# A change to a kernel

A Trainium2 kernel in raw Bass. Each change is traced through the code before it is run; then its result is given, and at the end why.

## The inputs

From the reference program:

~~~python
D_MODEL = 1024
BATCH = 1
SEQ = 256
DEPTH = 2
DEC_BATCH = 8
DEC_SEQ = 8
PAST_LEN = 256
PAGE_SIZE = 128
N_EVEN = (DEPTH + 1) // 2
N_ODD = DEPTH // 2
A_HEADS = 8
A_KV_HEADS = 2
A_HEAD_DIM = D_MODEL // 16
A_WIDTH = A_HEADS * A_HEAD_DIM
ROT_DIM = A_HEAD_DIM // 4
ROPE_THETA = 500000.0
IDX_HEADS = 4
IDX_DIM = A_HEAD_DIM
TOPK_MAX = 256
Q_BLOCK = 128
RET_HEADS = 4
RET_HEAD_DIM = D_MODEL // 8
RET_WIDTH = RET_HEADS * RET_HEAD_DIM
RET_THETA = 10000.0
RET_CHUNK = 128
D_RNN = D_MODEL
RG_BLOCKS = 8
RG_BLOCK_W = D_RNN // RG_BLOCKS
CONV_W = 4
RG_C = 8.0
D_FF = 128 * ((8 * D_MODEL // 3 + 127) // 128)
EPS = 1e-6
N_MOD = 9
EVEN_SIZES = (A_WIDTH, A_KV_HEADS * A_HEAD_DIM, A_KV_HEADS * A_HEAD_DIM, IDX_HEADS * IDX_DIM, IDX_HEADS, IDX_DIM,
              RET_WIDTH, RET_WIDTH, RET_WIDTH, RET_WIDTH)
P_EVEN = sum(EVEN_SIZES)
kernel_name = 'hybrid_dsa_retention_rglru_step'
~~~

The reference program's inputs, by name, type and shape:

~~~text
x_prompt: float32 [1, 256, 1024]
x_sample: float32 [8, 8, 1024]
cache_k: float32 [1, 20, 128, 2, 64]
cache_v: float32 [1, 20, 128, 2, 64]
cache_kidx: float32 [1, 20, 128, 64]
state_ret: float32 [1, 8, 4, 128, 128]
state_conv: float32 [1, 8, 3, 1024]
state_rglru: float32 [1, 8, 1024]
page_table: int32 [8, 2]
c_prompt: float32 [1, 1024]
c_sample: float32 [8, 1024]
w_ada: float32 [2, 1024, 9216]
b_ada: float32 [2, 9216]
g_pre: float32 [2, 3, 1024]
g_post: float32 [2, 3, 1024]
w_ffn_gate: float32 [2, 2, 1024, 2816]
w_ffn_up: float32 [2, 2, 1024, 2816]
w_ffn_down: float32 [2, 2, 2816, 1024]
w_in_even: float32 [1, 1024, 3140]
w_out_even: float32 [1, 1024, 1024]
w_in_odd: float32 [1, 1024, 2048]
w_out_odd: float32 [1, 1024, 1024]
conv_w: float32 [1, 4, 1024]
conv_b: float32 [1, 1024]
w_rg_a: float32 [1, 8, 128, 128]
b_rg_a: float32 [1, 1024]
w_rg_x: float32 [1, 8, 128, 128]
b_rg_x: float32 [1, 1024]
rg_lambda: float32 [1, 1024]
~~~

## The kernel

This version passes the check below. Parts that the changes do not touch are left out, as marked.

~~~python
from contextlib import ExitStack
import numpy as np
import concourse.bass as bass
from concourse import mybir
P = 128
F32 = mybir.dt.float32
F32R = mybir.dt.float32r
I32 = mybir.dt.int32
ALU = mybir.AluOpType
ACT = mybir.ActivationFunctionType
AX = mybir.AxisListType.X
D = 1024
KC = D // P
# ... lines 14 to 33 left out
NR = NH // NKV
NIH = 4
RH = 4
# ... lines 37 to 41 left out
LN_G = [float(np.log1p(-(2.0 ** (-5.0 - h)))) for h in range(RH)]
# ... lines 43 to 49 left out
B_RQK = 10
B_RV, B_RG = 18, 22
EVEN_BLOCKS = 26
EVEN_IN_TILES = EVEN_BLOCKS // 2
OUT_TILES = KC // 2
ODD_IN_TILES = KC
W_BASE = {}
_n = 0
for _stage, _count in (("gate0", FC), ("down0", 2 * KC), ("even_in", EVEN_IN_TILES),
                       ("even_out", OUT_TILES), ("gate1", FC), ("down1", 2 * KC),
                       ("gate2", FC), ("down2", 2 * KC), ("odd_in", ODD_IN_TILES),
                       ("odd_out", OUT_TILES), ("gate3", FC), ("down3", 2 * KC)):
    W_BASE[_stage] = _n
# ... lines 63 to 67 left out
def into(stage, others=0):
    return [(stage, "root", EXTRA), (stage, "spread", KC - EXTRA + others)]
ADA_PLAN += into("even_in")
LENT = 8
ADA_PLAN += [("attention", h, LENT) for h in range(RH - 1)]
ADA_PLAN += [("attention", RH - 1, LENT // 2), ("attention", RH, LENT // 2)]
ADA_PLAN += into("gate1", 2)
ADA_PLAN += [("gate1", 9, 6)]
# ... lines 76 to 79 left out
ADA_PLAN += into("gate3")
# ... lines 81 to 90 left out
ADA_TURNS = {("front", 1): [0], ("front", 2): [1], ("gate0", 8): [2], ("gate0", 16): [3], ("down0", 2): [4],
             ("attention", 0): [5, 6, 7, 8, 9], ("gate1", 0): [10], ("gate1", 13): [11], ("gate2", 0): [12],
             ("gate2", 13): [13], ("odd_tail", 0): [14], ("odd_out", 0): [15, 16], ("gate3", 0): [17]}
# ... lines 94 to 96 left out
EXTRA_STAGES = ("even_in", "gate1", "gate2", "odd_in", "gate3")
EXTRA_AT = {p: (stage, q) for stage in EXTRA_STAGES for q, p in enumerate(ADA_PIECES[stage, "root"])}
A_RANK = {p: r for r, p in enumerate(p for p in range(KC * A_UNITS)
                                     if p not in EXTRA_AT and p not in set(pieces_of("attention")))}
A_HELD = {r: p for p, r in A_RANK.items()}
EVEN_OUT_ORDER = [4, 5, 6, 7, 0, 1, 2, 3]
CR = 2
TN = 107
TC = (0, TN, TOK - TN)
NTC = len(TC)
# ... lines 107 to 114 left out
    def wait(self, at=None):
# ... lines 116 to 128 left out
def build(nc, t):
    with ExitStack() as ctx:
# ... lines 131 to 182 left out
        ry3 = sb("ry3", [TN, NTC])
# ... lines 184 to 186 left out
        eps = sb("eps", [P, 1])
        warm = sb("warm", [P, 1])
# ... lines 189 to 224 left out
        proj = pb("proj", [P, EVEN_BLOCKS, TOK])
# ... lines 226 to 243 left out
        qdec = pb("qdec", [P, RH, P + STOK])
        dec_p = pb("dec_p", [P, RH, P])
        dec_s = pb("dec_s", [STOK, RH, STOK])
        kdec = pb("kdec", [P, 2, RH])
# ... lines 248 to 276 left out
        w_split = sem("w_split")
# ... lines 278 to 318 left out
        PREP = {"gate0": 0, "even_in": 1, "even_out": 2, "gate1": 3, "gate2": 4, "odd_in": 5,
                "odd_out": 6, "gate3": 7}
        PNORM = {"gate0": 0, "even_in": 1, "gate1": 2, "gate2": 3, "odd_in": 4, "gate3": 5}
# ... lines 322 to 345 left out
        B_YSUM, B_MOMENTS, B_RY, B_RX = 2, 3, 6, 5
# ... lines 347 to 349 left out
        def y_stat(stage):
            return 2 * SUB[stage] + 2
# ... lines 352 to 377 left out
        orec_ready, orstd_ready = sem("orec_ready"), sem("orstd_ready")
        o_ready = sem("o_ready")
# ... lines 380 to 384 left out
        RQ = [B_RQK + 2 * h for h in range(RH)]
        RK = [B_RQK + 2 * h + 1 for h in range(RH)]
        CHUNKS = ((0, P), (P, P), (PTOK, STOK))
        UNITS = [("p", qt, j) for qt in range(2) for j in range(NR)] + [("s", bh, 0) for bh in range(2)]
        N_PU = 2 * NR
        def unit_keys(u):
            kind, a, _ = UNITS[u]
            return P * (a + 1) if kind == "p" else KEYS_S
        def unit_chunks(u):
            nk = unit_keys(u)
            return [(c, min(P, nk - P * c)) for c in range(-(-nk // P))]
        def logit_banks(u):
            nk = unit_keys(u)
            if UNITS[u][0] == "p":
                return ps[:, 4:6, 0:nk]
            first = 4 if u == N_PU else 0
            return ps[:, first:first + 2, 0:nk]
        def lent(q):
            cols = slice(1024 * (q % 2), 1024 * (q % 2 + 1))
            return w_raw[:, q // 2, cols] if q < 4 else (lent_hi, lent_lo)[q // 2 - 2][:, cols]
        def low_ahead(gp, stage, h):
# ... lines 406 to 411 stand in the diff
            ada_load(gp, ADA_PIECES[stage, "spread"][loaded:])
            extra_load(gp, stage)
            low_ahead(gp, stage, 0)
            for k in range(2, KC):
                samples(gp, stage, k)
        def extra_load(gp, stage):
            if stage == "gate1":
                gp.wait_ge(xn_ready, 8 * (PREP["even_out"] + 1))
                gp.wait_ge(kvo_stored, 16 * 3)
            else:
                gp.wait_ge(w_used, CR + XN_LAST[stage])
            for q, p in enumerate(ADA_PIECES[stage, "root"]):
                gp.dma_start(extra_slot(stage, q), row(t["ada"], p)).then_inc(ex_landed[q], 16)
        def extra_slot(stage, q):
            return (ex_out if stage == "gate1" else ex_xn)[:, q, :]
        XN_LAST = {"even_in": W_BASE["gate0"] + FC, "gate2": W_BASE["gate1"] + FC, "odd_in": W_BASE["gate2"] + FC,
                   "gate3": W_BASE["odd_in"] + ODD_IN_TILES}
# ... lines 429 to 440 left out
        def gp_even(gp):
# ... lines 442 to 450 left out
            for h in range(RH):
# ... lines 452 to 456 left out
                if h == 0:
                    gp.dma_start(t["k_o"], proj[:, B_K, :]).then_inc(kvo_stored, 16)
                    gp.dma_start(t["v_o"], proj[:, B_V, :]).then_inc(kvo_stored, 16)
                    gp.dma_start(t["ki_o"], proj[0:HD, B_KI, :]).then_inc(kvo_stored, 16)
                else:
                    store_states(gp, h - 1)
            store_states(gp, RH - 1)
# ... lines 464 to 479 left out
        def pe_even(pe, three_passes, w_half, two_tiles, ada_pieces, ada_transpose):
            base = W_BASE["even_in"]
            def rotate(b, r):
                pe.wait_ge(p_evac, PB + b + 1)
                pe.wait_ge(rope_done, CR + r - 1)
                pe.matmul(ps[:, 4 + r % 2, 0:TOK], perm[:, :], proj[:, b, :], start=True, stop=True)\
# ... lines 486 to 493 left out
            def value_columns():
                pe.wait_ge(p_evac, PB + B_WI + 1)
                for c, (c0, n) in enumerate(CHUNKS):
                    pe.transpose(ps[0:n, 6, P * c:P * (c + 1)], proj[:, B_V, c0:c0 + n], ident[:, :])
                    last = pe.transpose(ps[0:n, 6, 3 * P + NIH * c:3 * P + NIH * (c + 1)],
                                        proj[0:NIH, B_WI, c0:c0 + n], ident[0:NIH, 0:NIH])
                last.then_inc(vw_tr, 1)
            def index_prompt(qt, heads, bank):
                for x_, h in enumerate(heads):
# ... lines 503 to 506 left out
                    last = pe.matmul(ps[:, bank, nk * x_:nk * (x_ + 1)], proj[rows, B_QI + h // 2, P * qt:P * (qt + 1)],
                                     proj[rows, B_KI, 0:nk], start=True, stop=True)
# ... lines 509 to 512 left out
            def index_samples(bh):
                for b4 in range(4):
# ... lines 515 to 518 left out
                    last = pe.matmul(ps[rows, 6 + bh, PAST:KEYS_S], qb, proj[:, B_KI, PTOK:TOK], start=True, stop=True)
# ... lines 520 to 562 left out
            def spread(h):
                rq, rk, rv = proj[:, RQ[h], :], proj[:, RK[h], :], proj[:, B_RV + h, :]
                if h:
                    pe.wait_ge(st_ready, h)
                    pe.wait_ge(s2_ready, h)
                for bank, src, done in ((0, rk, tr_k), (1, rv, tr_v)):
                    for c, (c0, n) in enumerate(CHUNKS):
                        last = pe.transpose(ps[0:n, bank, c * P:(c + 1) * P], src[:, c0:c0 + n], ident[:, :])
                    last = pe.matmul(ps[STOK:P, bank, 2 * P:3 * P], src[:, PTOK:TOK], ident[:, :], start=True,
                                     stop=True)
                    last.then_inc(done, 1)
                for c in range(2):
                    pe.matmul(ps[:, 2, c * P:(c + 1) * P], rk[:, c * P:(c + 1) * P], rq[:, c * P:(c + 1) * P],
                              start=True, stop=True)
                pe.matmul(ps[0:STOK, 2, PTOK:TOK], rk[:, PTOK:TOK], rq[:, PTOK:TOK], start=True, stop=True)\
                  .then_inc(att_done, 1)
            def head_stat(h):
                pe.wait_ge(osq_ready, h + 1)
                pe.matmul(ps[:, 3, 0:TOK], ones_h[:, :], proj[:, RQ[h], :], start=True, stop=True)\
# ... lines 582 to 610 left out
            def logits(u):
# ... lines 612 to 615 left out
                elif u == N_PU:
                    pe.wait_ge(lg_ready, u)
                elif u == N_PU + 1:
                    pe.wait_ge(rep_ready, 1)
                for g in range(NKV):
                    rows = slice(HD * g, HD * (g + 1))
                    if kind == "p":
                        last = pe.matmul(out_[:, g, :], proj[rows, B_Q + j, P * a:P * (a + 1)],
                                         proj[rows, B_K, 0:unit_keys(u)], start=True, stop=True)
                        continue
                    for b4 in range(4):
# ... lines 627 to 630 left out
                        last = pe.matmul(out_[out, g, PAST:KEYS_S], qb, proj[rows, B_K, PTOK:TOK],
                                         start=True, stop=True)
                last.then_inc(lg_done, 1)
            def turn(u):
# ... lines 635 to 637 left out
                if u == N_PU:
                    pe.wait_ge(s2_ready, RH)
# ... lines 640 to 645 left out
            def weigh(u):
                kind, a, j = UNITS[u]
                pe.wait_ge(pt_ready, u + 1)
                if u:
                    pe.wait_ge(pv_out, min(u, N_PU))
# ... lines 651 to 675 left out
            for h in range(RH):
                spread(h)
# ... lines 678 to 683 left out
                if h < RH - 1:
                    pe.wait_ge(lg_ready, 2 * h + 2)
                    ada_pieces("attention", h)
                    turn(2 * h + 1)
                    pe.wait_ge(row_ready, 7 + h)
                    logits(2 * h + 2)
                else:
                    pe.wait_ge(bias_ready, 3)
                    pe.wait_ge(st_ready, RH)
                    for bh in range(2):
                        last = pe.matmul(ps[:, bh, 0:KEYS_S], rep_s[:, bh, :], bias_s[:, :], start=True, stop=True)
                    last.then_inc(rep_done, 1)
                    turn(N_PU - 1)
                    logits(N_PU)
                weigh(2 * h + 1)
            logits(N_PU + 1)
            head_stat(RH - 1)
            pe.wait_ge(lg_ready, N_PU + 1)
            ada_pieces("attention", RH - 1)
            turn(N_PU)
            ada_pieces("attention", RH)
# ... lines 705 to 711 stand in the diff
                if t_:
                    split_w(base + t_ + 1, (base + j + 1) % 2)
                for h in range(2):
                    if h == 0:
                        act.wait_ge(half_used, t_ + 1)
                    else:
                        act.wait_ge(w_used, CR + base + t_ + 1)
                    if B_RQK <= b < B_RQK + 8:
                        act.wait_ge(rope_done, CR + b + h - 3)
                        for to, of in ((0, HD), (HD, 0)):
                            last = act.activation(rope_b[to:to + HD, h, :], ps[of:of + HD, 2 * j + h, 0:TOK], kinds[h][0],
                                                  scale=kinds[h][1])
                        last.then_inc(crossed, 1)
                    act.activation(proj[:, b + h, :], ps[:, 2 * j + h, 0:TOK], kinds[h][0], scale=kinds[h][1])\
                       .then_inc(p_evac, 1)
            ada_copy(5)
            plain = (ACT.Copy, 1.0)
            key = (ACT.Copy, float(np.float32(P ** -0.5)))
            for b in range(0, EVEN_BLOCKS, 2):
                kinds = ((plain, key) if B_RQK <= b < B_RQK + 8 else
# ... lines 732 to 748 left out
            def spread(h):
                act.wait_ge(tr_k, h + 1)
                if h:
                    act.wait_ge(kvs_done, h)
                act.activation(kt[:, 0:2, :], ps[:, 0, 0:2 * P].rearrange("p (c n) -> p c n", c=2), ACT.Copy,
                               scale=kdec[:, 0, h:h + 1])
                act.activation(kt[:, 2, :], ps[:, 0, 2 * P:3 * P], ACT.Copy,
                               scale=kdec[:, 1, h:h + 1]).then_inc(kt_ready, 1)
# ... lines 757 to 776 left out
            act.activation(warm[:, :], eps[:, :], ACT.Exp)
            for h in range(RH):
                spread(h)
                exponents(2 * h)
                act.wait_ge(kv_done, h + 1)
                if h:
                    act.wait_ge(s2_ready, h)
                act.activation(s1[:, :], ps[:, 2, 0:P], ACT.Copy).then_inc(s1_ready, 1)
                turned(2 * h)
                exponents(2 * h + 1)
                act.wait_ge(o_done, h + 1)
                act.activation(f[:, 4 + h, :], ps[:, 3, 0:TOK], ACT.Copy)
                act.activation(proj[:, RQ[h], :], ps[:, 3, 0:TOK], ACT.Square).then_inc(osq_ready, 1)
                if h < RH - 1:
                    ada_copy(6 + h)
                else:
                    act.wait_ge(rep_done, 1)
                    act.activation(bias_r[:, :, :], ps[:, 0:2, 0:KEYS_S], ACT.Copy).then_inc(rep_ready, 1)
# ... lines 795 to 811 stand in the diff
            if x_ >= 2:
                act.wait_ge(relu_used, x_ - 1)
            bank, width = ((7, 4 * P), (6, 4 * P), (7, 4 * P), (6, KEYS_S), (7, KEYS_S))[x_]
            act.activation(relu[:, x_ % 2, 0:width], ps[:, bank, 0:width], ACT.Relu, scale=HD ** -0.5)\
               .then_inc(relu_ready, 1)
        def dve_even(dve, steps, split_w, softplus, ada_bias):
            base = W_BASE["even_in"]
            def rotate_halves(b, par):
                dve.wait_ge(p_evac, PB + b + 1)
                src = proj[:, b, :]
                dve.wait_ge(crossed, b - B_RQK + 1)
                steps.did(dve.tensor_tensor(rope_b[:, par, :], rope_b[:, par, :], ropet[:, 3, :], ALU.mult))
                steps.did(dve.tensor_tensor(src, src, ropet[:, 2, :], ALU.mult))
                steps.wait()
                dve.tensor_tensor(src, src, rope_b[:, par, :], ALU.add).then_inc(rope_done, 1)
            def rotate(b, r, par, kind):
                dve.wait_ge(p_evac, PB + b + 1)
                src = proj[:, b, :]
# ... lines 830 to 846 left out
            def score(qt, x_, heads):
                nk = P * (qt + 1)
                dve.wait_ge(relu_ready, x_ + 1)
                for y_, h in enumerate(heads):
# ... lines 851 to 860 left out
            for b in range(0, EVEN_BLOCKS, 2):
                if b != 8:
                    n = base + b // 2 + (2 if b < 8 else 1)
                    split_w(n, n % 2)
# ... lines 865 to 869 left out
                if b == 8:
# ... lines 871 to 874 left out
                    for r in range(NR):
                        dve.tensor_copy(qsm[:, :, r, :], tokens(proj[:, B_Q + r, PTOK:TOK]))
                    for s in range(2):
                        rows = slice(HD * s, HD * (s + 1))
                        for c in range(2):
                            last = dve.tensor_copy(qiz[rows, :, 2 * s + c, :], tokens(proj[rows, B_QI + c, PTOK:TOK]))
# ... lines 881 to 891 left out
                if B_RQK <= b < B_RQK + 8:
# ... lines 893 to 924 left out
            def spread(h):
                dve.wait_ge(tr_v, h + 1)
                if h:
                    dve.wait_ge(o_done, h)
                dve.tensor_copy(vt[:, 0:2, :], ps[:, 1, 0:2 * P].rearrange("p (c n) -> p c n", c=2))
                dve.tensor_copy(vt[:, 2, :], ps[:, 1, 2 * P:3 * P]).then_inc(vt_ready, 1)
                dve.tensor_tensor(qd[:, :], proj[:, RQ[h], P:2 * P], qdec[:, h, 0:P], ALU.mult)
                dve.tensor_tensor(qz[:, :].rearrange("p (b w) -> p b w", b=NB)[:, :, 0:NT],
                                  tokens(proj[:, RQ[h], PTOK:TOK]), tokens(qdec[:, h, P:P + STOK]), ALU.mult)\
                   .then_inc(qd_ready, 1)
                dve.wait_ge(att_done, h + 1)
                dve.tensor_tensor(am[:, :, :], ps[:, 2, 0:2 * P].rearrange("p (c n) -> p c n", c=2),
                                  dec_p[:, h, :].unsqueeze(1).to_broadcast([P, 2, P]), ALU.mult)
                dve.tensor_tensor(am_s[:, :], ps[0:STOK, 2, PTOK:TOK], dec_s[:, h, :], ALU.mult)\
                   .then_inc(am_ready, 1)
            def variance(h):
                dve.wait_ge(ostat_done, h + 1)
                dve.tensor_scalar(proj[:, RK[h], :], ps[:, 3, 0:TOK], EPS, None, ALU.add).then_inc(ovar_ready, 1)
            def invert(h):
                dve.wait_ge(ovar_ready, h + 1)
                dve.reciprocal(proj[:, RK[h], :], proj[:, RK[h], :]).then_inc(orec_ready, 1)
# ... lines 946 to 953 left out
            def soft(u):
# ... lines 955 to 961 left out
                if u == N_PU:
# ... lines 963 to 976 left out
            def leave(u):
                kind, a, j = UNITS[u]
                dve.wait_ge(pv_done, u + 1)
                if kind == "p":
                    dve.tensor_copy(f[:, j, P * a:P * (a + 1)], ps[:, 7, 0:P]).then_inc(pv_out, 1)
                    return
                for g in range(NKV):
                    rows = slice(HD * g, HD * (g + 1))
                    src = ps[rows, 7, :].rearrange("p (b g r t) -> p g b r t", b=NB, g=NKV, r=NR)
                    for r in range(NR):
                        last = dve.tensor_copy(tokens(f[rows, r, PTOK:TOK]), src[:, g, :, r, :])
                last.then_inc(o_ready, 1)
# ... lines 989 to 993 left out
            for h in range(RH):
                spread(h)
# ... lines 996 to 1010 left out
                if h:
                    dve.wait_ge(st_stored, 32 * h)
                dve.scalar_tensor_tensor(s2[:, :], s1[:, :], CDEC_P[h], ps[:, 2, P:2 * P], ALU.mult, ALU.add)\
                   .then_inc(s2_ready, 1)
                states(h)
                leave(2 * h)
                divide(2 * h + 1)
                if h:
                    invert(h - 1)
                soft(2 * h + 2)
                leave(2 * h + 1)
            soft(N_PU + 1)
            variance(RH - 1)
            divide(N_PU)
            divide(N_PU + 1)
            invert(RH - 1)
            steps.did(dve.tensor_tensor(f[:, 4:8, :], f[:, 4:8, :], proj[:, B_RG:B_RG + RH, :], ALU.mult))
            def low(i, k):
# ... lines 1029 to 1041 stand in the diff
        taps_ready, history_set = sem("taps_ready"), sem("history_set")
        conv_ready = sem("conv_ready")
        rg_done, rg_act = sem("rg_done"), sem("rg_act")
        tanh_ready, aa_ready = sem("tanh_ready"), sem("aa_ready")
        m2_ready, mult_ready, b_ready = sem("m2_ready"), sem("mult_ready"), sem("b_ready")
        gelu_ready, y_ready, odd_stored = sem("gelu_ready"), sem("y_ready"), sem("odd_stored")
        tails_ready, hl_ready = sem("tails_ready"), sem("hl_ready")
        def odd_constants(sp_):
            sp_.wait_ge(w_used, CR + W_BASE["odd_in"])
            sp_.wait_ge(moments_done, SUB["down2"] + 1)
            for dst, src in ((cst[:, :, :, :], t["conv_state"]), (cw[:, :, :], t["conv_w"]), (cb[:, :, :], t["conv_b"]),
                             (brg[:, :, :], t["b_rg"]), (h0[:, :, :], t["h0"]), (wrg[:, :, :], t["w_rg"])):
                sp_.dma_start(dst, src).then_inc(odd_in_dma, 16)
        def gp_odd(gp):
            ada_load(gp, pieces_of("odd_tail"))
            ada_load(gp, ADA_PIECES["gate3", "spread"])
            gp.wait_ge(tails_ready, 1)
            gp.dma_start(t["tails"], tails[:, :, :, :]).then_inc(odd_stored, 16)
            gp.wait_ge(hl_ready, 1)
            gp.dma_start(t["hlast"], hlast[:, :, :]).then_inc(odd_stored, 16)
        def pe_odd(pe, three_passes, w_half, two_tiles, ada_pieces, ada_transpose):
# ... lines 1063 to 1083 left out
            for q in range(4, 2 * KC):
# ... lines 1085 to 1088 left out
                if q == KC + 2:
                    pe.wait_ge(rg_act, 2 * KC)
                    ada_transpose("odd_tail", 0)
        def act_odd(act, steps, split_w, n_half, ada_copy):
# ... lines 1093 to 1096 left out
            done = EVEN_IN_TILES + OUT_TILES
            def split_half(c, h):
                if h == 0:
                    act.wait_ge(half_used, done + c - 1)
                    split_w(base + c, (base + c) % 2, only=(0,), used=False)
                else:
                    split_w(base + c, (base + c) % 2, only=(1,))
# ... lines 1104 to 1169 left out
            for c in range(KC):
                act.wait_ge(m2_ready, c + 1)
                act.activation(gtmp[:, c, :], gtmp[:, c, :], ACT.Sqrt).then_inc(mult_ready, 1)
# ... lines 1173 to 1192 left out
        def dve_odd(dve, steps, split_w, ada_bias):
# ... lines 1194 to 1216 left out
            def low_half(c, h):
                split_w(base + c, (base + c) % 2, only=(h,))
# ... lines 1219 to 1277 left out
            def low(k):
                dve.wait_ge(xn_high, 8 * PREP["odd_out"] + k + 1)
                dve.tensor_tensor(out_lo[:, k, :], f[:, k, :], out_hi[:, k, :].bitcast(F32), ALU.subtract)\
                   .then_inc(xn_ready, 1)
# ... lines 1282 to 1296 left out
            low(0)
            output(2)
            low(1)
            low_half(9, 0)
            output(3)
            low(2)
            output(4)
            low(3)
            low_half(9, 1)
            for c in range(5, KC):
                output(c)
                low(c - 1)
            low(KC - 1)
# ... lines 1310 to 1314 left out
        def _(sp_):
            def load_w(src, tile, n, width=2048, only=(0, 1)):
                s = slot(n)
                for h in only:
                    cols = halves(width)[h]
                    if not (isinstance(n, int) and n < 2):
                        sp_.wait_ge(w_split, CR + 2 * n + h - 3)
# ... lines 1322 to 1344 left out
            load_w(t["gu"], 0, 0, only=(0,))
            for p in range(14, 2 * KC):
                load_a(p)
            load_w(t["gu"], 0, 0, only=(1,))
# ... lines 1349 to 1367 left out
            def lent_loads():
                pieces = pieces_of("attention")
                for i, p in enumerate(pieces):
                    q = i % LENT
                    if i < 4:
                        sp_.wait_ge(w_split, CR + 2 * (W_BASE["even_out"] + q // 2))
# ... lines 1374 to 1388 left out
            proj_loads("even_out", EVEN_IN_TILES, range(1, OUT_TILES))
# ... lines 1390 to 1393 left out
            proj_loads("odd_in", EVEN_IN_TILES + OUT_TILES, range(2))
            odd_constants(sp_)
            proj_loads("odd_in", EVEN_IN_TILES + OUT_TILES, range(2, ODD_IN_TILES))
            proj_loads("odd_out", EVEN_IN_TILES + OUT_TILES + ODD_IN_TILES, range(OUT_TILES))
            gate_loads(3)
            down_loads(3)
            for k in range(KC):
                sp_.wait_ge(x_ready, 8 * 5 + k + 1)
                sp_.dma_start(t["y"][k], x[:, k, :]).then_inc(out_done, 16)
            sp_.wait_ge(out_done, 16 * KC)
        @block.tensor
        def _(pe):
            def three_passes(out, s, w_at, xhi, xlo, start, stop):
                hi = w_hi[s][:, w_at:w_at + P]
                pe.matmul(out, hi, xhi, start=start, stop=False)
                pe.matmul(out, hi, xlo, start=False, stop=False)
                return pe.matmul(out, w_lo[s][:, w_at:w_at + P], xhi, start=False, stop=stop)
            def w_half(n, h):
                pe.wait_ge(w_split, CR + 2 * n + h + 1)
            def both_blocks(stage, s, banks):
# ... lines 1414 to 1419 stand in the diff
                                            xn_lo[:, k, :], i == 0, i == KC - 1)
                        if i == KC - 1 and b == 0:
                            last.then_inc(half_used, 1)
                return last
            def two_tiles(stage, signal_half=False, behind=2):
                n = W_BASE[stage]
                hi, lo = (out_hi, out_lo) if stage == "odd_out" else (xn_hi, xn_lo)
                order = [(0, k) for k in range(behind)]
                for k in range(behind, KC):
                    order += [(0, k), (1, k - behind)]
                order += [(1, k) for k in range(KC - behind, KC)]
                for y_, k in order:
                    if k == 0 and stage == "odd_out":
                        pe.wait_ge(o_evac, 2 * KC - 2 + 2 * y_)
                    if y_ == 0:
                        ada_pieces(stage, ("first", k))
                        pe.wait_ge(xn_ready, 8 * PREP[stage] + k + 1)
                    for b in range(2):
# ... lines 1438 to 1445 left out
            def ada_pieces(stage, i):
                for p in at_pieces(stage, i):
# ... lines 1448 to 1452 left out
                    elif stage == "attention":
# ... lines 1454 to 1465 left out
                    if stage != "attention":
# ... lines 1467 to 1479 left out
            def ada_transpose(stage, i):
                units = turns(stage, i)
                if units and units[0]:
                    pe.wait_ge(mod_ready, units[0])
                for y_, u in enumerate(units):
                    pe.wait_ge(row_ready, u + 1)
                    for c in range(2):
                        col = (8 * y_ + 4 * c) * NCOND
                        last = pe.matmul(ps[:, B_MOD, col:col + 4 * NCOND],
                                         ada_row[:, u % A_ROWS, c * P:(c + 1) * P], sel4[:, :], start=True, stop=True)
                    last.then_inc(sel_done, 1)
            def token_sums(bank, col, src, start, stop):
                for c, c0 in enumerate(TC):
# ... lines 1493 to 1496 left out
            def spread(s, r3, bank):
                pe.wait_ge(rstd_ready, s)
                for c, c0 in enumerate(TC):
                    last = pe.matmul(ps[:, bank, c0:c0 + TN], r3[:, c:c + 1].to_broadcast([TN, P]),
                                     ident[0:TN, 0:TN], start=True, stop=True)
                last.then_inc(r_ready, 1)
            def stat_x(prep):
                pe.wait_ge(sqx_added, 1)
                token_sums(B_YSUM, 0, sqacc[:, :], True, True).then_inc(stat_done, 1)
            def stat_last(stage):
                pe.wait_ge(y_evac, CR + 8 * (SUB[stage] + 1))
                token_sums(B_YSUM, 0, sqacc[:, :], True, True).then_inc(stat_done, 1)
                spread(y_stat(stage), ry3, B_RY)
            def ff_sums(stage):
                pe.wait_ge(ff_added, 6 * (SUB[stage] + 1))
                token_sums(B_MOMENTS, NTC, sums_of(stage)["ff_sum"], True, False)
            def stats(stage, prep):
                w, q = sums_of(stage), 8 * SUB[stage]
                pe.wait_ge(y_evac, CR + q + 7)
                token_sums(B_YSUM, 0, sqacc[:, :], True, False)
                pe.wait_ge(sq_ready, q + 8)
                token_sums(B_YSUM, 0, sq2[:, 1, :], False, True).then_inc(stat_done, 1)
                if stage.startswith("down"):
                    pe.wait_ge(xf_added, 7 * (SUB[stage] + 1))
# ... lines 1521 to 1530 stand in the diff
                token_sums(B_MOMENTS, NTC, w["ff"][:, 1, :], False, True).then_inc(moments_done, 1)
                ada_pieces(prep, "root")
                spread(x_stat(prep), rx3, B_RX)
                ada_pieces(prep, "spread")
            def gate_up(ff):
                stage = f"gate{ff}"
                def body(i, first=False):
                    if first:
                        pe.wait_ge(gu_free, CR + FC * ff)
                        two_tiles(stage)
                        ada_transpose(stage, 0)
                        return
                    for j in range(2):
                        n, p, s = W_BASE[stage] + 2 * i + j, FC * ff + 2 * i + j, (W_BASE[stage] + j) % 2
                        if ff < N_FFN - 1:
                            ada_pieces(stage, 2 * i + j)
                        pe.wait_ge(gu_free, CR + p - 1)
# ... lines 1548 to 1553 left out
                        ada_transpose(stage, 2 * i + j)
                gate_loops(pe, ff, body)
            def down(ff):
                stage = f"down{ff}"
                pe.wait_ge(mid_ready, FC * (ff + 1) - 1)
                def body(i, end=False):
                    for m in range(2):
# ... lines 1561 to 1578 left out
                        if ff < N_FFN - 1:
                            ada_transpose(stage, 2 * i + m)
                down_loops(pe, ff, body)
            def out_projection(stage):
# ... lines 1583 to 1597 left out
                if stage == "odd_out":
                    pe.wait_ge(y_evac, CR + 8 * SUB[stage])
                    two_tiles(stage, True, 3)
                    ada_transpose(stage, 0)
# ... lines 1602 to 1620 left out
            ada_transpose("front", 1)
            spread(x_stat("gate0"), rx3, B_RY)
            ada_pieces("front", 2)
            ada_transpose("front", 2)
# ... lines 1625 to 1628 left out
            pe_even(pe, three_passes, w_half, two_tiles, ada_pieces, ada_transpose)
            out_projection("even_out")
            stats("even_out", "gate1")
# ... lines 1632 to 1637 left out
            pe_odd(pe, three_passes, w_half, two_tiles, ada_pieces, ada_transpose)
            out_projection("odd_out")
            stats("odd_out", "gate3")
# ... lines 1641 to 1644 left out
        def _(act):
            def sqrt_table():
                act.activation(warm[:, :], eps[:, :], ACT.Sqrt)
            def split_w(n, s, width=2048, only=(0, 1), used=True):
                if used:
                    act.wait_ge(w_used, CR + n - 1)
                for h in only:
                    cols = halves(width)[h]
                    act.wait_ge(w_landed[s][h], 16 * (half_of(n) + 1))
                    act.activation(w_hi[s][:, cols], w_raw[:, s, cols], ACT.Copy).then_inc(w_high, 1)
# ... lines 1655 to 1664 left out
            def ahead(stage, only=(0, 1)):
                split_w(W_BASE[stage] + 1, (W_BASE[stage] + 1) % 2, only=only)
            def root_y(stage):
                act.wait_ge(stat_done, SUB[stage] + 2)
                act.activation(rms3[:, :], ps[0:TN, B_YSUM, 0:WIDE * NTC:WIDE], ACT.Sqrt, bias=eps[0:TN, 0:1]).then_inc(rms_ready, 1)
            def root_front():
                act.wait_ge(stat_done, 1)
                act.activation(rms3[:, :], ps[0:TN, B_YSUM, 0:WIDE * NTC:WIDE], ACT.Sqrt, bias=eps[0:TN, 0:1]).then_inc(rms_ready, 1)
            def root_x(prep):
                act.wait_ge(mean_ready, PNORM[prep])
                act.activation(rms3[:, :], mean_x[:, :], ACT.Sqrt, bias=eps[0:TN, 0:1]).then_inc(rms_ready, 1)
# ... lines 1676 to 1697 left out
            def gate_up(ff):
                stage = f"gate{ff}"
                def body(i, first=False):
                    for j in range(2):
                        n, p = W_BASE[stage] + 2 * i + j, FC * ff + 2 * i + j
                        if first and j == 0:
                            act.activation(warm[:, :], eps[:, :], ACT.Silu)
                            ada_copy(*turns(stage, 0))
                            split_w(n + 2, n % 2, only=(0,))
                        elif not first:
                            n_half[0] = (W_BASE[stage] + j + 1) // 2 + i
                            split_w(n + 1, (W_BASE[stage] + j + 1) % 2)
# ... lines 1710 to 1714 left out
                        if first and j == 0:
                            split_w(n + 2, n % 2, only=(1,))
# ... lines 1717 to 1719 left out
            def leave(stage, q, b, m):
                bank = ODD_OUT_BANKS[m] if stage == "odd_out" else b
                act.wait_ge(y_evac, CR + q - 1)
                first = isinstance(m, int) and m == 0
                act.activation(sqacc[:, :] if first else sq2[:, b, :], ps[:, bank, 0:TOK], ACT.Square).then_inc(sq_ready, 1)
                act.activation(at(f, m)[:, 0:PTOK], ps[:, bank, 0:PTOK], ACT.Copy,
                               scale=gate_of(stage, m)[:, 0:1]).then_inc(f_copied, 1)
# ... lines 1727 to 1734 left out
            def down(ff):
                stage = f"down{ff}"
                act.wait_ge(coef_ready, 2 * SUB[stage] + 2)
                def body(i, last=False):
                    for m in range(2):
                        for h in range(2):
                            j = 2 * m + h
                            if not (last and ff == N_FFN - 1 and j == 3):
                                n_half[0] = (W_BASE[stage] + j + 1) // 2 + 2 * i
                                split_w(W_BASE[stage] + 4 * i + j + 1, (W_BASE[stage] + j + 1) % 2,
# ... lines 1745 to 1751 left out
                        leave(stage, 8 * SUB[stage] + 2 * i + m, m, 2 * i + m)
                down_loops(act, ff, body)
            def out_projection(stage, done):
                act.wait_ge(coef_ready, 2 * SUB[stage] + 2)
                for i in range(OUT_TILES):
                    n, q = W_BASE[stage] + i, 8 * SUB[stage] + 2 * i
                    if i or stage == "even_out":
                        split_w(n + 1, (n + 1) % 2)
# ... lines 1760 to 1764 left out
                    leave(stage, q, 0, 2 * i)
                    square_f(stage, 2 * i)
                    act.wait_ge(w_used, CR + n + 1)
                    leave(stage, q + 1, 1, 2 * i + 1)
# ... lines 1769 to 1782 left out
            split_w(0, 0, only=(0,))
            ada_copy(*turns("front", 2))
            split_w(0, 0, only=(1,))
# ... lines 1786 to 1790 left out
            act_even(act, steps, split_w, n_half, ada_copy)
            out_projection("even_out", EVEN_IN_TILES)
            roots("even_out", "gate1")
            modulate("gate1")
# ... lines 1795 to 1802 left out
            act_odd(act, steps, split_w, n_half, ada_copy)
            out_projection("odd_out", EVEN_IN_TILES + OUT_TILES + ODD_IN_TILES)
            roots("odd_out", "gate3")
            modulate("gate3")
# ... lines 1807 to 1811 left out
        def _(dve):
            def split_w(n, s, width=2048, only=(0, 1)):
                for h in only:
                    cols = halves(width)[h]
                    dve.wait_ge(w_high, 2 * n + h + 1)
                    dve.tensor_tensor(w_lo[s][:, cols], w_raw[:, s, cols], w_hi[s][:, cols].bitcast(F32),
                                      ALU.subtract).then_inc(w_split, 1)
            def ada_bias(stage, i):
# ... lines 1820 to 1822 left out
                for y_, u in enumerate(units):
# ... lines 1824 to 1844 left out
            def ahead(stage, only=(0, 1)):
                split_w(W_BASE[stage] + 1, (W_BASE[stage] + 1) % 2, only=only)
# ... lines 1847 to 1849 left out
            def mean_square(stage, prep):
# ... lines 1851 to 1853 left out
                dve.wait_ge(rstd_ready, y_stat(stage))
                steps.did(dve.tensor_tensor(s3[:, :], m_ff, ry3[:, :], ALU.mult))
# ... lines 1856 to 1858 left out
                steps.did(dve.tensor_tensor(p3, p3, ry3[:, :], ALU.mult))
# ... lines 1860 to 1864 left out
            def grow(k):
                marks[k] = steps.did(dve.tensor_tensor(f[:, k, :], f[:, k, :], ps[:, B_RY, 0:TOK], ALU.mult))
# ... lines 1867 to 1869 left out
            def normed(prep, stage=None):
                j, sub = PREP[prep], PNORM[prep]
                def low(k):
                    dve.wait_ge(xn_high, 8 * j + k + 1)
                    dve.tensor_tensor(xn_lo[:, k, :], f[:, k, :], xn_hi[:, k, :].bitcast(F32), ALU.subtract)\
                       .then_inc(xn_ready, 1)
# ... lines 1876 to 1888 left out
                def late_chunks():
                    residual(2)
                    scaled(2)
                    low(1)
                    residual(3)
                    scaled(3)
                    low(2)
                    dve.wait_ge(w_split, CR + 2 * W_BASE[prep] + 3)
# ... lines 1897 to 1899 left out
                    low(3)
                    for k in range(5, KC):
# ... lines 1902 to 1904 left out
                        low(k - 1)
                    low(KC - 1)
# ... lines 1907 to 1912 left out
                if sub == 0:
# ... lines 1914 to 1916 left out
                    low(0)
                    sample_shift(2, 6)
                    split_w(0, 0, only=(1,))
                    low(1)
                    ahead(prep, (0,))
                    low(2)
                    low(3)
                    ahead(prep, (1,))
                    for k in range(4, KC):
                        low(k)
                    return
                dve.wait_ge(r_ready, y_stat(stage))
# ... lines 1929 to 1941 left out
                low(0)
                late_chunks()
            def gate_up(ff):
                stage = f"gate{ff}"
                def body(i, first=False):
                    for j in range(2):
                        n, p = W_BASE[stage] + 2 * i + j, FC * ff + 2 * i + j
                        if first and j == 0:
                            split_w(n + 2, n % 2, only=(0,))
                        elif not first:
                            split_w(n + 1, (W_BASE[stage] + j + 1) % 2)
# ... lines 1953 to 1956 left out
                        if first and j == 0:
                            split_w(n + 2, n % 2, only=(1,))
# ... lines 1959 to 1963 left out
            def leave(stage, q, b, m):
                dve.wait_ge(f_copied, q + 1)
                dve.tensor_tensor(tokens(at(f, m)[:, PTOK:TOK]), tokens(ps[:, b, PTOK:TOK]),
                                  per_sample(at(modT, gate_at(SUB[stage], 0) + m)[:, 1:NCOND]), ALU.mult)
                dve.wait_ge(y_evac, CR + q)
                dve.tensor_tensor(sqacc[:, :], sqacc[:, :], sq2[:, b, :], ALU.add).then_inc(y_evac, 1)
# ... lines 1970 to 2003 left out
            def down(ff):
# ... lines 2005 to 2008 left out
                def body(i, last=False):
                    for m in range(2):
                        for h in range(2):
                            j = 2 * m + h
                            if not (last and ff == N_FFN - 1 and j == 3):
                                split_w(W_BASE[stage] + 4 * i + j + 1, (W_BASE[stage] + j + 1) % 2,
                                        2048 if last and j == 3 else HFC * P)
                            if h == 0 and ff < N_FFN - 1 and 2 * i + m:
                                add_ff(stage, 2 * i + m - 1)
                        if ff < N_FFN - 1 and last and m == 0:
                            scale_factors(ff + 1 + (ff > 0))
                        dve.wait_ge(w_used, CR + W_BASE[stage] + 4 * i + 2 * m + 2)
                        if ff < N_FFN - 1:
                            leave_with_moments(stage, m, 2 * i + m)
                        else:
                            leave(stage, 8 * SUB[stage] + 2 * i + m, m, 2 * i + m)
                        ada_bias(stage, 2 * i + m)
                down_loops(dve, ff, body)
            def out_projection(stage, done):
                gate_factors(SUB[stage])
# ... lines 2029 to 2035 stand in the diff
                    leave_with_moments(stage, 0, 2 * i)
                    if i == 1:
                        ada_bias(stage, 0)
                    elif i == 2:
                        scale_factors(2 if stage == "even_out" else 5)
                    dve.wait_ge(w_used, CR + n + 1)
                    add_ff(stage, 2 * i)
                    leave_with_moments(stage, 1, 2 * i + 1)
            def sum_squares():
                for k in range(1, KC):
                    dve.wait_ge(sqx_ready, k + 1)
                    if k > 1:
                        steps.wait()
                    steps.did(dve.tensor_tensor(sqacc[:, :], sqacc[:, :] if k > 1 else sqx[:, 0, :], sqx[:, k, :],
                                                ALU.add))
                steps.wait()
                dve.sem_inc(sqx_added, 1)
            def scale_x():
                dve.tensor_copy(mean_x[:, :], ps[0:TN, B_YSUM, 0:WIDE * NTC:WIDE])
                dve.wait_ge(r_ready, x_stat("gate0"))
                for k in range(KC):
                    dve.tensor_tensor(f[:, k, :], x[:, k, :], ps[:, B_RY, 0:TOK], ALU.mult).then_inc(xr_ready, 1)
# ... lines 2058 to 2088 left out
            for s_, v in ((w_split, CR), (gu_free, CR), (y_evac, CR), (rope_done, CR)):
                dve.sem_inc(s_, v)
            dve.memset(c32[:, :, :], 0.0).then_inc(c_zero, 1)
            dve.memset(eps[:, :], EPS)
            sum_squares()
            softplus_start()
            dve.wait_ge(const_in, 16 * 5)
            dve.wait_ge(bada_in, 16)
            invert(x_stat("gate0"), rx3)
            ada_bias("front", 1)
            scale_x()
            split_w(0, 0, only=(0,))
            ada_bias("front", 2)
            scale_factors(0)
            normed("gate0")
            gate_up(0)
            down(0)
            invert(y_stat("down0"), ry3)
            normed("even_in", "down0")
# ... lines 2108 to 2113 stand in the diff
            invert(y_stat("down1"), ry3)
            normed("gate2", "down1")
            gate_up(2)
            down(2)
            invert(y_stat("down2"), ry3)
            normed("odd_in", "down2")
# ... lines 2120 to 2125 stand in the diff
            down(3)
            invert(y_stat("down3"), ry3)
            dve.wait_ge(r_ready, y_stat("down3"))
            for k in range(KC):
                grow(k)
                if k:
                    add(k - 1)
            add(KC - 1)
        @block.gpsimd
        def _(gp):
            gp.wait_ge(w_landed[1][1], 16)
            ada_load(gp, pieces_of("gate0") + pieces_of("down0"))
            boundary(gp, "even_in")
            gp.wait_ge(const_in, 16 * 5)
            gp_even(gp)
            gp.wait_ge(pv_done, len(UNITS))
            boundary(gp, "gate1")
            ada_load(gp, ADA_PIECES["gate1", 9])
# ... lines 2144 to 2147 left out
            boundary(gp, "gate3", KC - EXTRA)
            gp.wait_ge(odd_stored, 32)
def tables():
# ... lines 2151 to 2178 left out
    out["qdec"] = np.broadcast_to(np.exp((step[None, P:] + 1.0) * lg[:, None]), (P, RH, P + STOK))
    kd = np.zeros((P, 2, RH))
# ... lines 2181 to 2201 left out
def lay_out(a):
# ... lines 2203 to 2223 left out
    for h in range(RH):
# ... lines 2225 to 2251 left out
OUTS = {"y": (KC, P, TOK), "k_o": (P, TOK), "v_o": (P, TOK), "ki_o": (HD, TOK), "ret_p": (RH, P, P),
        "ret_s": (NB, RH, P, P), "tails": (P, KC, NCOND, 3), "hlast": (P, KC, NCOND)}
# ... lines 2254 to 2279 left out
~~~

## The check

Each version is built for the chip and then run in the instruction-level simulator with its race detector on. The run must end, and the outputs must be finite and agree with the reference within bounds. A version can fail by a data race, a semaphore race, a deadlock, NaN or inf, wrong values, a read of memory that it has not written, or a refusal by the build. The simulator fills memory that was never written with NaN and refuses most reads of bytes that still belong to an earlier tile. The race detector takes semaphore waits and drains, with what follows from them, as order. Queue order serves between TensorE's matmuls and transposes, except in the row-tile case below; on another engine it does not order a compute instruction's write after an earlier compute instruction's read, whatever the distance. It also counts as data races, when nothing orders them, two engines on one PSUM bank and 32-partition quadrant, reads included; two matmuls from different row tiles of one tiling mode into one bank and quadrant; and two Pool instructions in which different Q7 cores both read or both write the same 16 partitions, the cores being counted from each operand's start partition. A wait on an engine's compute instruction covers its earlier compute instructions. Most reads of SBUF or PSUM bytes last written under another tensor's name are refused, padding included.

## Change 1, to the kernel above

~~~diff
--- before.py
+++ after.py
@@ -406,6 +406,7 @@
             n = W_BASE[stage] + 1
             cols = halves(2048)[h]
             gp.wait_ge(w_high, 2 * n + h + 1)
+            gp.wait_ge(w_split, CR + 2 * n + h)
             gp.tensor_tensor(w_lo[n % 2][:, cols], w_raw[:, n % 2, cols], w_hi[n % 2][:, cols].bitcast(F32),
                              ALU.subtract).then_inc(w_split, 1)
         def boundary(gp, stage, loaded=0):
@@ -705,7 +706,6 @@
             turn(N_PU + 1)
             weigh(N_PU)
             weigh(N_PU + 1)
-            ada_transpose("attention", 0)
         def act_even(act, steps, split_w, n_half, ada_copy):
             base = W_BASE["even_in"]
             def evacuate(t_, j, b, kinds):
@@ -795,17 +795,19 @@
                 turned(2 * h + 1)
             exponents(N_PU)
             exponents(N_PU + 1)
+            act.activation(warm[:, :], eps[:, :], ACT.Sqrt)
             turned(N_PU)
+            act.wait_ge(orec_ready, RH - 1)
+            act.activation(proj[:, B_RQK:B_RQK + 6:2, :], proj[:, B_RQK + 1:B_RQK + 6:2, :], ACT.Sqrt)\
+               .then_inc(orstd_ready, 1)
+            act.wait_ge(orec_ready, RH)
+            act.activation(proj[:, RQ[RH - 1], :], proj[:, RK[RH - 1], :], ACT.Sqrt).then_inc(orstd_ready, 1)
             turned(N_PU + 1)
             ada_copy(9)
-            act.wait_ge(orec_ready, RH)
-            act.activation(proj[:, B_RQK:B_RQK + 8:2, :], proj[:, B_RQK + 1:B_RQK + 8:2, :], ACT.Sqrt)\
-               .then_inc(orstd_ready, 1)
             act.wait_ge(st_stored, 32 * RH)
             act.wait_ge(kvo_stored, 16 * 3)
             for i, k in enumerate(EVEN_OUT_ORDER):
-                if i % 4 == 0:
-                    act.wait_ge(o_ready, i // 4 + 1)
+                act.wait_ge(o_ready, min(i, RH) + 1)
                 act.activation(xn_hi[:, k, :], f[:, k, :], ACT.Copy).then_inc(xn_high, 1)
         def rectify(act, x_):
             act.wait_ge(ix_done, x_ + 1)
@@ -1029,13 +1031,21 @@
                 dve.wait_ge(xn_high, 8 * PREP["even_out"] + i + 1)
                 dve.tensor_tensor(xn_lo[:, k, :], f[:, k, :], xn_hi[:, k, :].bitcast(F32), ALU.subtract)\
                    .then_inc(xn_ready, 1)
+            def normalized(h):
+                dve.wait_ge(orstd_ready, 1 if h < RH - 1 else 2)
+                dve.tensor_tensor(f[:, 4 + h, :], f[:, 4 + h, :], proj[:, RQ[h], :], ALU.mult).then_inc(o_ready, 1)
             steps.wait()
-            dve.wait_ge(orstd_ready, 1)
-            dve.tensor_tensor(f[:, 4:8, :], f[:, 4:8, :], proj[:, B_RQK:B_RQK + 8:2, :], ALU.mult).then_inc(o_ready, 1)
-            for i, k in enumerate(EVEN_OUT_ORDER):
-                if i == 4:
-                    leave(N_PU + 1)
-                low(i, k)
+            normalized(0)
+            normalized(1)
+            low(0, 4)
+            normalized(2)
+            low(1, 5)
+            normalized(3)
+            low(2, 6)
+            low(3, 7)
+            leave(N_PU + 1)
+            for i in range(RH, KC):
+                low(i, EVEN_OUT_ORDER[i])
             ada_bias("attention", 0)
         odd_in_dma = sem("odd_in_dma")
         o_evac = sem("o_evac")
@@ -1414,6 +1424,8 @@
                 w_half(W_BASE[stage], 0)
                 w_half(W_BASE[stage], 1)
                 for i, k in enumerate(EVEN_OUT_ORDER if stage == "even_out" else range(KC)):
+                    if i == RH:
+                        ada_transpose("attention", 0)
                     pe.wait_ge(xn_ready, 8 * PREP[stage] + i + 1)
                     for b in range(2):
                         last = three_passes(ps[:, banks[b], 0:TOK], s, (b * KC + k) * P, xn_hi[:, k, :],
@@ -1521,10 +1533,10 @@
                     token_sums(B_MOMENTS, 0, w["xf_sum"], False, False)
                     spread(y_stat(stage), ry3, B_RY)
                 else:
-                    spread(y_stat(stage), ry3, B_RY)
                     ff_sums(stage)
                     pe.wait_ge(xf_added, 7 * (SUB[stage] + 1))
                     token_sums(B_MOMENTS, 0, w["xf_sum"], False, False)
+                    spread(y_stat(stage), ry3, B_RY)
                 pe.wait_ge(xf_ready, SUB[stage] + 1)
                 token_sums(B_MOMENTS, 0, w["xf"], False, False)
                 pe.wait_ge(ff_ready, q + 8)
@@ -2029,7 +2041,7 @@
                 for i in range(OUT_TILES):
                     n = W_BASE[stage] + i
                     if i or stage == "even_out":
-                        split_w(n + 1, (n + 1) % 2)
+                        split_w(n + 1, (n + 1) % 2, only=(0,) if i == OUT_TILES - 1 else (0, 1))
                     if i:
                         add_ff(stage, 2 * i - 1)
                     dve.wait_ge(half_used, done + i + 1)
@@ -2108,6 +2120,7 @@
             dve_even(dve, steps, split_w, softplus, ada_bias)
             out_projection("even_out", EVEN_IN_TILES)
             invert(y_stat("even_out"), ry3)
+            split_w(W_BASE["gate1"], W_BASE["gate1"] % 2, only=(1,))
             normed("gate1", "even_out")
             gate_up(1)
             down(1)
@@ -2120,6 +2133,7 @@
             dve_odd(dve, steps, split_w, ada_bias)
             out_projection("odd_out", EVEN_IN_TILES + OUT_TILES + ODD_IN_TILES)
             invert(y_stat("odd_out"), ry3)
+            split_w(W_BASE["gate3"], W_BASE["gate3"] % 2, only=(1,))
             normed("gate3", "odd_out")
             dve.wait_ge(odd_stored, 32)
             gate_up(3)
~~~

### Trace

1. Diff, hunk by hunk.
 - `low_ahead` (Pool): a second wait, `w_split >= CR + 2 * n + h`.
 - End of `pe_even`: `ada_transpose("attention", 0)` (bank `B_MOD`, units 5 to 9) removed.
 - `act_even` tail: warm-up Sqrt, the big Sqrt cut into heads 0-2 and head 3, placed before `turned(N_PU + 1)`; `orstd_ready` now reaches 2; `o_ready` waits become `min(i, RH) + 1`.
 - `dve_even` tail: `normalized(h)` per head, interleaved with `low`; `leave(N_PU + 1)` after `low(3, 7)`.
 - `both_blocks`: the transpose runs at `i == RH`.
 - `stats`: the `B_RY` spread of the projections moves behind two sums in bank 3.
 - DVE `out_projection`: last split takes half 0 only; half 1 is split after `invert`, before `normed("gate1")` and `normed("gate3")`.

2. Pool wait. `low_ahead(gp, stage, 0)` has n = base + 1, so it asks for CR + 2·base + 2: both halves of the stage's first tile are split. For even_in, gate2 and odd_in the DVE makes both in `down`, at `last and j == 3`, since 4·3 + 3 + 1 = 16 = 2·KC lands on the next base. For gate1 and gate3 half 0 comes in `out_projection` at i = 3 and half 1 after `invert`. The Pool's increment is then always number 2·base + 3, matching `dve.wait_ge(w_split, CR + 2 * W_BASE[prep] + 3)`. Without the new wait, the delayed half 1 and the Pool's half could swap; the wait closes that.

3. Can that Pool wait close a cycle? DVE half 1 needs `w_high` 2·base + 2, which ACT gives in its unchanged `split_w(n + 1, ...)` at i = 3, before `roots`. It also stands after `invert(y_stat(...))`, which needs ACT's `root_y`, hence `stat_done` from PE's `token_sums`. PE's waits up to there are `y_evac` and `sq_ready`, neither from the Pool. In `boundary` the ada and extra loads precede `low_ahead`, so PE's root pieces do not wait behind it. SP's reload of the slot, tile base + 2, half 1, waits CR + 2·base + 2, so `w_raw` stays whole for the late split. `w_lo` half 1 of that slot has its old readers covered: ACT waited `w_used` CR + n - 1 before raising `w_high`. No cycle and no overwrite.

4. ACT's earlier Sqrt. Slice `B_RQK:B_RQK + 6:2` is blocks 10, 12, 14; the source is 11, 13, 15. Head 3 is 16 from 17. Three inverts are done in the loop (h = 1, 2, 3) and the fourth after `divide(N_PU + 1)`. Writing RQ[h] over PE's `head_stat` read: `ostat_done` → `variance` → `invert` → `orec_ready` orders it. DVE's `qd` read lies earlier on the DVE than `invert`. While ACT writes 10, 12, 14, DVE may work on block 17; disjoint.

5. Does ACT, now held at `orec_ready` RH before `turned(9)`, starve its own producer? DVE reaches `invert(3)` through `soft(9)`, `variance(3)`, `divide(8)`, `divide(9)`. `soft(9)` needs `logits(9)`, which needs `rep_ready`, given inside ACT's loop. `variance(3)` needs `head_stat(3)`, hence `osq_ready` 4, also in the loop. The divides consume `exponents(8)` and `exponents(9)`, both issued before the new wait, as is `turned(8)`. `divide`'s body is left out; nothing printed makes it need `turned(9)`. PE meanwhile does ada pieces and `turn(9)`, then waits for `pt_ready`. ACT resumes, so the printed order drains.

6. `o_ready` counts. `normalized(0..3)` give 1 to 4. `leave` for an "s" unit covers all NB samples and adds one; only the `leave(N_PU + 1)` call is printed here, giving 5, consistent with the old total of 2. ACT waits 1, 2, 3, 4, 5, 5, 5, 5. DVE trips: `low(0,4)` needs ACT's first copy (o_ready 1, given); `low(1,5)` needs 2; `low(2,6)` needs 3, and `low(3,7)` needs 4, after `normalized(3)`. Then `leave` gives 5 and `low(4..7)` follow for k = 0..3. A semaphore wait stands between each normalise and the read of that chunk, and `steps.wait()` orders the RG product before `normalized(0)`. The Trainium skill warns that queue order does not make a DVE read-after-write safe; these waits cover it.

7. Moved transpose. PE finishes i = 0..3 of even_out, then needs `mod_ready` 5 and `row_ready` 10. ACT's `ada_copy(9)` precedes all `xn_hi` copies, so `row_ready` 10 is met already by then. DVE's `ada_bias("attention", 0)` follows all `low` calls, and those do not need the transpose. Is `both_blocks` called for other stages, repeating it? The odd_out path prints `two_tiles`; `pe_even` and `pe_odd` receive only `two_tiles`; the gates call `two_tiles`. The even_out call itself is left out, but no printed caller contradicts one call.

8. Bank at the new place. The block groups are open in even_out's banks, evacuated as `leave(..., 0, ...)` and `leave(..., 1, ...)`, banks 0 and 1; `B_MOD`'s number is left out. Might it be 7, which `leave(N_PU + 1)` reads? The old place came straight after `weigh(N_PU + 1)` with no wait on that evacuation, so the move adds no earlier exposure. Might it share 0 or 1? `ada_transpose` also runs inside `down`, whose results leave from 0 and 1, which speaks against that. The Trainium skill states that first_mm clears bits of only its own 2 KiB bank, so in a separate bank it leaves the open groups intact.

9. `stats`. Formerly `spread` waited `rstd_ready`, ordering PE behind `invert`; now `ff_sums` and the xf sum start earlier. `ff_added` 6 per stage comes by `add_ff(..., 6)` at i = 3, before `leave(7)` and `invert`. `xf_added` has the same wait before `spread` on the "down" path, fed by the same `leave_with_moments`; its increments are in left-out lines, but in "down" too `invert` comes after. So no cycle follows.

10. Is bank 3 free when `ff_sums` writes? For even_out the last readers were `head_stat`'s consumers, ordered through `orec_ready`. For odd_out `ODD_OUT_BANKS` is left out: if block 7 used bank 3, ACT's f copy and DVE's evacuation might still read it, as `sq_ready` q + 8 covers only the square. No printed line puts block 7 there. Group flags: `ff_sums` starts bank 3, and the xf sum uses start False on other columns, as before; the `B_RY` spread starts bank 6 only.

11. The added `warm` Sqrt reads `eps` and writes a scratch cell, legal on ACT; later copies live in every table set, as the Trainium skill says of the cheap functions. New names are only a local function, and no buffer grows.

12. Weighing: all followed counts balance, and no cycle closes. The riskiest new accesses are the Pool's increment beside the delayed half 1, closed by the added `w_split` wait, and bank 3 in odd_out, where the decisive table is left out. The forecast is that the version passes.

Verdict before the run: it passes the check (chance of passing: 80 in 100).

### Result

The version passed the check. It also gave the right result on a Trainium2 chip.

## Why change 1 passed

A near version failed with a semaphore race:

~~~text
SemaphoreRace: SP (I-392) waits for semaphore $105 w_split >= 114, which can be met by DVE (I-13111) (incremented it to 114) and also by Pool (I-15113) (incremented it to 115): on hardware the wait may pass after either.
~~~

From that version to this one:

~~~diff
--- before.py
+++ after.py
@@ -407,4 +407,5 @@
             cols = halves(2048)[h]
             gp.wait_ge(w_high, 2 * n + h + 1)
+            gp.wait_ge(w_split, CR + 2 * n + h)
             gp.tensor_tensor(w_lo[n % 2][:, cols], w_raw[:, n % 2, cols], w_hi[n % 2][:, cols].bitcast(F32),
                              ALU.subtract).then_inc(w_split, 1)
~~~

The delicate place is the `w_split` count around gate1. With D_FF = 128 · 22, the tile bases give gate1 = 22 + 16 + 13 + 4 = 55. Half 0 of tile 55 takes `w_split` to 113. The change moves half 1 behind `invert`, as `split_w(W_BASE["gate1"], W_BASE["gate1"] % 2, only=(1,))`, and that makes 114. Pool's `low_ahead` splits half 0 of tile 56 and makes 115.

SP waits `CR + 2 * n + h - 3`, which is 114 for tile 57, half 1: the load that replaces tile 55's raw half 1. In the near version Pool waited only for `w_high` 113. ACT can give that while the DVE has not yet finished its late split, so Pool's increment could be the one that makes 114. SP might then load over bytes that the DVE has yet to read. That is the message's triple: SP at 114, DVE 114, Pool 115.

The added `gp.wait_ge(w_split, CR + 2 * n + h)` asks for 2 + 112 + 0 = 114, so Pool comes after the DVE's half. The rule behind the message: a wait must not be one that an increment it did not count can meet, as can happen when that increment is ordered neither after the wait nor after the increments that the wait counted. In the kernel before the change, the `split_w` in `out_projection` made both halves before `invert`. Gate3 has the same shape and the same wait; the message names only the one pair.

The trace in hindsight. The forecast was right. Steps 2 and 3 decided it: step 2's "the delayed half 1 and the Pool's half could swap" is the near version's fault, and step 3's SP count, CR + 2·base + 2, recounts to 114 for base 55. Steps 5, 7, 8, 9 and 10 leaned on left-out lines: the bodies of `divide`, `turned` and `ada_copy`, the call of `both_blocks`, the values of `B_MOD` and `ODD_OUT_BANKS`, and the increments of `xf_added`. The result settles these for this version: no deadlock, and no bank conflict was reported on bank 3 or on the moved transpose's bank. The values behind them remain unprinted.

To carry over. When one engine's increment of a counting semaphore is moved later and another engine increments the same semaphore, check that the other engine's increment is ordered after the moved one, for example by a wait for the count just below its own, or after each wait that it could otherwise meet, and recompute which tile's load each value releases.
